# A change to a kernel

A Trainium2 kernel in Tile. Each change is traced through the code before it is run; then its result is given, and at the end why.

## The reference

~~~python
import jax, jax.numpy as jnp
from jax import lax
import numpy as np
D_MODEL = 2048
BATCH = 1
SEQ = 512
DEPTH = 1
N_META = 16
POOL_WIDTH = D_MODEL
POOL_WINDOWS = (2, 4, 8, 16)
POOL_GROUPS = len(POOL_WINDOWS)
POOL_GROUP_DIM = POOL_WIDTH // POOL_GROUPS
LRU_WIDTH = D_MODEL
LRU_HEAD_DIM = 256
LRU_HEADS = LRU_WIDTH // LRU_HEAD_DIM
CONV_WIDTH = 4
LRU_C = 8.0
D_FF = 4 * D_MODEL
NORM_EPS = 1e-6
IN_SPLITS = (POOL_WIDTH,
             POOL_WIDTH + LRU_WIDTH,
             POOL_WIDTH + 2 * LRU_WIDTH,
             POOL_WIDTH + 2 * LRU_WIDTH + D_MODEL)
IN_COLS = POOL_WIDTH + 2 * LRU_WIDTH + 2 * D_MODEL
kernel_name = "hybrid_pool_rglru_gated_block"
def rmsnorm(x, g):
    xf = x.astype(jnp.float32)
    y = xf * lax.rsqrt(jnp.mean(xf * xf, axis=-1, keepdims=True) + NORM_EPS)
    return (y * g.astype(jnp.float32)).astype(x.dtype)
def causal_window_mean(v, w):
    T = v.shape[1]
    c = lax.cumsum(v, axis=1)
    c_shift = jnp.pad(c, ((0, 0), (w, 0), (0, 0)))[:, :T]
    cnt = jnp.minimum(jnp.arange(1, T + 1), w).astype(jnp.float32)
    return (c - c_shift) / cnt[None, :, None]
def pool_mixer(v, pool_w, pool_scale):
    B, T, _ = v.shape
    vf = v.astype(jnp.float32)
    diffs = []
    for g, w in enumerate(POOL_WINDOWS):
        vg = vf[..., g * POOL_GROUP_DIM:(g + 1) * POOL_GROUP_DIM]
        diffs.append(causal_window_mean(vg, w) - vg)
    d = jnp.stack(diffs, axis=2)
    y = jnp.einsum('btgc,gcd->btgd', d, pool_w.astype(jnp.float32))
    y = y.reshape(B, T, POOL_WIDTH) * pool_scale.astype(jnp.float32)
    return y.astype(v.dtype)
def causal_depthwise_conv(x, w, b):
    y = lax.conv_general_dilated(
        x, w[:, None, :].astype(x.dtype), window_strides=(1,),
        padding=((CONV_WIDTH - 1, 0),),
        dimension_numbers=('NWC', 'WIO', 'NWC'),
        feature_group_count=x.shape[-1])
    return y + b.astype(x.dtype)
def rg_lru(xc, gate_a_w, gate_a_b, gate_x_w, gate_x_b, lam):
    B, T, W = xc.shape
    xf = xc.astype(jnp.float32)
    xh = xf.reshape(B, T, LRU_HEADS, LRU_HEAD_DIM)
    r = jax.nn.sigmoid(jnp.einsum('bthi,hij->bthj', xh, gate_a_w.astype(jnp.float32))
                       + gate_a_b.astype(jnp.float32)).reshape(B, T, W)
    i = jax.nn.sigmoid(jnp.einsum('bthi,hij->bthj', xh, gate_x_w.astype(jnp.float32))
                       + gate_x_b.astype(jnp.float32)).reshape(B, T, W)
    log_a = -LRU_C * r * jax.nn.softplus(-lam.astype(jnp.float32))
    a = jnp.exp(log_a)
    mult = jnp.sqrt(-jnp.expm1(2.0 * log_a))
    bt = mult * (i * xf)
    def combine(left, right):
        a1, b1 = left
        a2, b2 = right
        return a1 * a2, a2 * b1 + b2
    _, h = lax.associative_scan(combine, (a, bt), axis=1)
    return h.astype(xc.dtype)
def setup_inputs(seed: int = 0) -> dict:
    key = jax.random.key(seed)
    ks = jax.random.split(key, 20)
    f32 = jnp.float32
    x = jax.random.normal(ks[0], (BATCH, SEQ, D_MODEL), f32)
    meta_tokens = jax.random.normal(ks[1], (N_META, D_MODEL), f32)
    norm1_g = 1.0 + 0.02 * jax.random.normal(ks[2], (DEPTH, D_MODEL), f32)
    w_in = jax.random.normal(ks[3], (DEPTH, D_MODEL, IN_COLS), f32) * D_MODEL ** -0.5
    pool_w = jax.random.normal(ks[4], (DEPTH, POOL_GROUPS, POOL_GROUP_DIM, POOL_GROUP_DIM), f32) * POOL_GROUP_DIM ** -0.5
    pool_scale = 1.0 + 0.02 * jax.random.normal(ks[5], (DEPTH, POOL_WIDTH), f32)
    conv_w = jax.random.normal(ks[6], (DEPTH, CONV_WIDTH, LRU_WIDTH), f32) * CONV_WIDTH ** -0.5
    conv_b = 0.01 * jax.random.normal(ks[7], (DEPTH, LRU_WIDTH), f32)
    gate_a_w = jax.random.normal(ks[8], (DEPTH, LRU_HEADS, LRU_HEAD_DIM, LRU_HEAD_DIM), f32) * LRU_HEAD_DIM ** -0.5
    gate_a_b = 0.01 * jax.random.normal(ks[9], (DEPTH, LRU_HEADS, LRU_HEAD_DIM), f32)
    gate_x_w = jax.random.normal(ks[10], (DEPTH, LRU_HEADS, LRU_HEAD_DIM, LRU_HEAD_DIM), f32) * LRU_HEAD_DIM ** -0.5
    gate_x_b = 0.01 * jax.random.normal(ks[11], (DEPTH, LRU_HEADS, LRU_HEAD_DIM), f32)
    u = jax.random.uniform(ks[12], (DEPTH, LRU_WIDTH), f32, minval=0.9, maxval=0.999)
    s = u ** (1.0 / LRU_C)
    lru_lambda = jnp.log(s) - jnp.log1p(-s)
    w_out = jax.random.normal(ks[13], (DEPTH, D_MODEL, D_MODEL), f32) * D_MODEL ** -0.5
    norm2_g = 1.0 + 0.02 * jax.random.normal(ks[14], (DEPTH, D_MODEL), f32)
    mlp_w1 = jax.random.normal(ks[15], (DEPTH, D_MODEL, D_FF), f32) * D_MODEL ** -0.5
    mlp_w2 = jax.random.normal(ks[16], (DEPTH, D_FF, D_MODEL), f32) * D_FF ** -0.5
    final_g = 1.0 + 0.02 * jax.random.normal(ks[17], (D_MODEL,), f32)
    return {"x": x, "meta_tokens": meta_tokens, "norm1_g": norm1_g, "w_in": w_in,
            "pool_w": pool_w, "pool_scale": pool_scale, "conv_w": conv_w, "conv_b": conv_b,
            "gate_a_w": gate_a_w, "gate_a_b": gate_a_b, "gate_x_w": gate_x_w, "gate_x_b": gate_x_b,
            "lru_lambda": lru_lambda, "w_out": w_out, "norm2_g": norm2_g,
            "mlp_w1": mlp_w1, "mlp_w2": mlp_w2, "final_g": final_g}
def reference(x, meta_tokens, norm1_g, w_in, pool_w, pool_scale, conv_w, conv_b,
              gate_a_w, gate_a_b, gate_x_w, gate_x_b, lru_lambda, w_out, norm2_g,
              mlp_w1, mlp_w2, final_g):
    B = x.shape[0]
    meta = jnp.broadcast_to(meta_tokens[None].astype(x.dtype), (B, N_META, x.shape[-1]))
    h = jnp.concatenate([meta, x], axis=1)
    for l in range(DEPTH):
        u = rmsnorm(h, norm1_g[l])
        proj = u @ w_in[l]
        v_pool, v_lru, v_gelu, g_pool, g_lru = jnp.split(proj, IN_SPLITS, axis=-1)
        pool_out = pool_mixer(v_pool, pool_w[l], pool_scale[l])
        xc = causal_depthwise_conv(v_lru, conv_w[l], conv_b[l])
        lru_out = rg_lru(xc, gate_a_w[l], gate_a_b[l], gate_x_w[l], gate_x_b[l],
                         lru_lambda[l]) * jax.nn.gelu(v_gelu)
        merged = jax.nn.sigmoid(g_pool) * pool_out + jax.nn.sigmoid(g_lru) * lru_out
        h = h + merged @ w_out[l]
        u2 = rmsnorm(h, norm2_g[l])
        h = h + jnp.square(jax.nn.relu(u2 @ mlp_w1[l])) @ mlp_w2[l]
    out = rmsnorm(h, final_g)
    return out[:, N_META:]
_drawn_inputs = setup_inputs
def setup_inputs(seed=0):
    import zlib
    import numpy as np
    out = dict(_drawn_inputs(seed))
    spreads = {}
    factors = {'norm1_g': 4.827,
     'pool_scale': 17.268,
     'conv_b': 10.495,
     'gate_a_b': 200.0,
     'gate_x_b': 193.207,
     'norm2_g': 13.447,
     'final_g': 22.345}
    for name, (base, spread) in spreads.items():
        noise = np.random.default_rng([zlib.crc32(name.encode()), seed]).standard_normal(out[name].shape)
        drawn = base * np.exp(spread * noise) if base else spread * noise
        out[name] = __import__('jax').numpy.asarray(drawn.astype(out[name].dtype))
    for name, factor in factors.items():
        out[name] = (out[name] * factor).astype(out[name].dtype)
    return out
~~~

## The kernel

This version passes the check below. Parts that the changes do not touch are left out, as marked.

~~~python
import contextlib
from contextlib import ExitStack
import numpy as np
import concourse.bass as bass
import concourse.bacc as bacc
import concourse.tile as tile
from concourse import mybir
from concourse.bass_utils import run_bass_kernel_spmd
F32 = mybir.dt.float32
F32R = mybir.dt.float32r
AF = mybir.ActivationFunctionType
ALU = mybir.AluOpType
PSUM = bass.MemoryType.PSUM
P = 128
D = 2048
META = 16
SEQ = 512
T = META + SEQ
TH = T // 2
HS = SEQ // 2
KD = D // P
FF = 4 * D
HEADS = 8
EPS = 1e-6
CH = 1024
SW = 2 * T
XW = 576
B0 = META + HS
JS = 31
WIN = 8
ORDER = [(JS + q) % 8 for q in range(8)]
COLS = [c + 8 * a for c in range(8) for a in range(2)]
PARAMS = ["g1", "g2", "gf", "ps", "cb", "ab", "xb", "lam", "cw0", "cw1", "cw2", "cw3"]
class Weights:
    def __init__(self, nc, pool, sums, raw_bufs, bufs):
        self.nc, self.pool, self.bufs, self.ahead = nc, pool, bufs, bufs - 2
        self.raw_bufs = raw_bufs
        self.free = {"raw": raw_bufs, "w21": 0}
        self.loads, self.ops = [], []
        self.loaded = self.split = self.used = 0
        self.raw, self.parts = {}, {}
# ... lines 42 to 47 stand in the diff
        self.ops.append((k, [], [k]))
    def strassen(self, w11, w12, w21, w22, late=False):
        n = len(self.loads)
        if self.first_set is None:
            self.first_set = len(self.ops)
        src = {"a": w11, "b": w12, "c": w21, "d": w22}
        key = {x: n + i for i, x in enumerate("abcd" if late else "acdb")}
        self.loads += [(src[x], "w21" if x == "c" else "raw") for x in key]
        a, b, c, d = (key[x] for x in "abcd")
        s = ("s", n)
        ops = [
            (a, [], []),
            (s, [(s, c, d)], []),
            (s, [(s, s, a)], []),
            (b, [], []),
            (c, [(c, c, a)], [a, c]),
            (s, [(s, s, b)], [b, s]),
            (d, [], [d]),
        ]
        if late:
            ops.insert(1, ops.pop(3))
        self.ops += ops
# ... lines 70 to 72 left out
    def _load(self):
# ... lines 74 to 77 left out
        pool, bufs = (self.pool, self.raw_bufs) if tag == "raw" else (self.sums, 2)
        t = pool.tile([P, CH if tag == "raw" else SW], F32, tag=tag, name=f"{tag}{i}", bufs=bufs)[:, :n]
# ... lines 80 to 82 left out
        else:
            at = 0
# ... lines 85 to 87 left out
        self.raw[i] = t
        self.loaded += 1
        self.free[tag] -= 1
    def _split(self):
        i = self.split
        nc = self.nc
        key, sums, done = self.ops[i]
        for o, x, y in sums:
            while max(k for k in (x, y) if isinstance(k, int)) >= self.loaded:
                self._load()
            if o not in self.raw:
                t = self.sums.tile([P, SW], F32, tag="sum", name=f"sum{o[1]}", bufs=2)
                self.raw[o] = t[:, : self.raw[x].shape[-1]]
            with self.behind(i):
                nc.vector.tensor_tensor(self.raw[o], self.raw[x], self.raw[y], op=ALU.add)
        while isinstance(key, int) and key >= self.loaded:
            self._load()
        raw = self.raw[key]
        n = raw.shape[-1]
# ... lines 107 to 113 stand in the diff
            self.raw.pop(k)
            if isinstance(k, int):
                self.free[self.loads[k][1]] += 1
        self.split += 1
    def prefetch(self, loads=10**9):
# ... lines 119 to 123 left out
    def ready(self, splits):
        while self.split < min(splits, len(self.ops)):
            self._split()
            self.prefetch()
    def next(self):
        i = self.used
        self.ready(i + 1)
        self.used += 1
        return self.parts.pop(i)
    def advance(self):
        self.ready(self.used + self.ahead)
def build(ctx, tc, nc, xt_d, par_d, w_in_d, gate_d, pool_d, woa_d, wob_d, woc_d, w1_d, w2_d, w2t_d,
          out_d):
    V, S, G, PE = nc.vector, nc.scalar, nc.gpsimd, nc.tensor
    first = ctx.enter_context(tc.tile_pool(name="first", bufs=1))
    V.memset(first.tile([P, 32], F32, name="lead"), 0.0)
    wpool = ctx.enter_context(tc.tile_pool(name="wpool", bufs=1))
    const = ctx.enter_context(tc.tile_pool(name="const", bufs=1))
    late = ctx.enter_context(ExitStack())
    sums_pool = late.enter_context(tc.tile_pool(name="sums", bufs=1, side="right"))
    W = Weights(nc, wpool, sums_pool, 4, 4)
    dram = ctx.enter_context(tc.tile_pool(name="dram", bufs=1, space=bass.MemoryType.DRAM))
    par = const.tile([P, len(PARAMS) * KD], F32, name="par")
    def pv(name, c=None):
        j = PARAMS.index(name) * KD
        return par[:, j : j + KD] if c is None else par[:, j + c : j + c + 1]
    ones = const.tile([P, P], F32, name="ones")
# ... lines 151 to 154 left out
    scale = const.tile([P, T], F32, name="scale")
    PL = 16 * TH
# ... lines 157 to 161 left out
    def place(i, width=HS):
# ... lines 163 to 165 left out
        if i < 6:
            t, at = (a1, i * PL) if i < 4 else (a2, (i - 4) * 16 * HS)
# ... lines 168 to 172 left out
    def fill(i, src, n, width=HS):
# ... lines 174 to 178 left out
        elif i < 6:
            t, at = (a1, i * PL) if i < 4 else (a2, (i - 4) * 16 * HS)
# ... lines 181 to 187 left out
    def ux(k, part):
        at = (2 * k + part) * XW
        return a1[:, at : at + B0], a1[:, at + XW - HS : at + XW]
    def dsp_at(c):
        at = 16 * HS + 2 * (c % 4) * SEQ
        return tuple(a2[:, at + i * SEQ : at + (i + 1) * SEQ] for i in range(2))
    def merged(i):
        at = i // 2 * PL + 16 + i % 2 * 4 * SEQ
# ... lines 196 to 200 left out
    jobs = "V2_0 VL_2 VR_0 VL_3 GA_0 VP_2 GA_1 VP_3 VL_4 PW_0 VL_5 F_0 VP_4 GA_2 VP_5 F_1 VL_6 VP_6 F_2 VL_7"
    jobs += " VP_7 GA_3 F_3 VL_8 PW_1 VL_9 F_4 VP_8 GA_4 VP_9 VL_10 F_5 VP_10 VL_11 F_6 VP_11 GA_5 VL_12 PW_2 F_7"
    jobs += " VL_13 VP_12 GA_6 VP_13 VP_14 VL_14 VL_15 VP_15 GA_7 PW_3"
    jobs = [(j.split("_")[0], int(j.split("_")[1])) for j in jobs.split()]
# ... lines 205 to 254 left out
        V.tensor_tensor(t[1], t[0], lam, op=ALU.max)
        S.activation(t[2], t[1], AF.Sigmoid, scale=-1.0)
        V.tensor_scalar(t[3], t[2], -1.0, 2.0, op0=ALU.mult, op1=ALU.add)
        V.reciprocal(t[3], t[3])
        V.tensor_tensor(t[3], t[3], t[2], op=ALU.mult)
        V.tensor_tensor(t[2], t[3], t[3], op=ALU.mult)
# ... lines 261 to 264 left out
        V.scalar_tensor_tensor(p, p, 1.0, t[3], op0=ALU.add, op1=ALU.mult)
        V.tensor_scalar(t[0], t[0], 0.0, 4.0, op0=ALU.max, op1=ALU.mult)
        V.scalar_tensor_tensor(sp4, p, 8.0, t[0], op0=ALU.mult, op1=ALU.add)
# ... lines 268 to 272 left out
        V.tensor_tensor(tmp2, out, out, op=ALU.mult)
        V.tensor_tensor(tmp2, tmp2, tmp, op=ALU.mult)
        V.tensor_scalar(tmp2, tmp2, -0.5, 1.5, op0=ALU.mult, op1=ALU.add)
        V.tensor_tensor(out, out, tmp2, op=ALU.mult)
    h_sp = [dram.tile([P, 2 * SEQ], F32, name=f"hsp{k}") for k in range(8)]
    y_sp = [dram.tile([P, (7 if j < JS else 4) * HS], F32, name=f"ysp{j}") for j in range(32)]
    lr_sp, pl_sp = ([dram.tile([P, 2, SEQ], F32, name=f"{x}{c}") for c in range(8)] for x in ("lr", "pl"))
    m_sp = [dram.tile([P, 4 * SEQ], F32, name=f"msp{c}") for c in range(8)]
    f_sp = {r: dram.tile([P, 2, 8 * HS], F32, name=f"fsp_{r}") for r in ("x11", "t2", "x21", "t3", "x22", "t4")}
# ... lines 282 to 291 left out
    with ExitStack() as mx:
        ps2 = mx.enter_context(tc.tile_pool(name="ps2", bufs=4, space=PSUM))
        mp = mx.enter_context(tc.tile_pool(name="mp", bufs=1, side="right"))
        def tmp(name):
            return mp.tile([P, T + 3], F32, tag="g", name=name, bufs=8)
        def keep(name):
            return mp.tile([P, T + 3], F32, tag="xc", name=name, bufs=4)
# ... lines 299 to 304 left out
        nx = x_stage.enter_context(tc.tile_pool(name="nx", bufs=1))
        ssq = [nx.tile([P, T], F32, name=f"ssq{i}") for i in range(4)]
# ... lines 307 to 317 left out
        def tokens(t):
            return t[:, 512 - B0 : 512 + HS]
        def norm1():
# ... lines 321 to 326 left out
            rms_scale(scale, ssq[0], ssq[2], ssq[3])
        def products(ts, ws, ks):
            for (hi, lo), t in zip(ws, ts):
                for b, o in enumerate(cut(tokens(t))):
                    for k in ks:
                        s = slice(k % 8 * P, (k % 8 + 1) * P)
                        mm3(o, (hi[:, s], lo[:, s]), ux(k, 0)[b], ux(k, 1)[b], k == 0, k == KD - 1)
        def in_proj(name, n, head=None, side=2):
            ts = [psum_v(f"{name}{j}") for j in range(n)]
            for h in range(2):
                ws = [W.next() for _ in range(n)]
                step = 1 if n > 1 else side
                for k in range(8 * h, 8 * h + 8, step):
                    for i in range(step):
                        if head is not None:
                            head(k + i)
                    products(ts, ws, range(k, k + step))
# ... lines 344 to 349 stand in the diff
            S.activation(v[:, 3:], tokens(t), AF.Copy)
            pend.append((c, v))
        def job_V2(c):
            ts = in_proj("ps_v2", 2, split_x)
# ... lines 354 to 357 left out
        def job_VR(c):
            nonlocal a2
            ts = in_proj("ps_vr", 2, lambda k: norm1() if k == 4 else None)
            x_stage.close()
            pool = ends.enter_context(tc.tile_pool(name="a2", bufs=1, reuse_waits="tile"))
            a2 = pool.tile([P, 42 * HS], F32R, name="a2")
            softplus4()
            for i, v in pend:
                V.tensor_tensor(v[:, 3:], v[:, 3:], scale, op=ALU.mult)
# ... lines 367 to 378 left out
        def conv(c, v):
            x = xc[c] = keep(f"xc{c}")[:, :T]
            S.activation(x, v[:, 3 : 3 + T], AF.Identity, scale=pv("cw3", c), bias=pv("cb", c))
            for j in (2, 1, 0):
                V.scalar_tensor_tensor(x, v[:, j : j + T], pv(f"cw{j}", c), x,
                                       op0=ALU.mult, op1=ALU.add)
            t = sums_pool.tile([P, SW], F32R, tag=("sum", "w21")[c % 2], name=f"xs{c}", bufs=2)
            hi, lo = xs[c] = t[:, :T], t[:, T:]
            S.activation(hi, x, AF.Copy)
            V.tensor_tensor(lo, x, hi.bitcast(F32), op=ALU.subtract)
        def job_GA(hd):
            hi, lo = W.next()
            pt = {}
            for gate in range(2):
                for co in range(2):
                    t = psum_v(f"ga{hd}{gate}{co}")
                    for b, o in enumerate(cut(tokens(t))):
                        for ci in range(2):
                            at = gate * 512 + ci * 256 + co * P
# ... lines 398 to 407 stand in the diff
                e = e1[co] = tmp(f"e{hd}{co}")[:, :T]
                S.activation(e, r, AF.Exp, scale=sp8[:, c : c + 1])
                S.activation(r, r, AF.Tanh, scale=sp4[:, c : c + 1])
                S.activation(e, e, AF.Copy, bias=1.0)
            for co in range(2):
                r, e = pt[0, co], e1[co]
                n = tmp(f"n{hd}{co}")[:, :T]
# ... lines 415 to 421 stand in the diff
                V.scalar_tensor_tensor(m, m, -0.5, n, op0=ALU.mult, op1=ALU.mult)
                G.tensor_tensor(i, i, xc[c], op=ALU.mult)
                V.tensor_tensor(i, i, m, op=ALU.mult)
# ... lines 425 to 431 stand in the diff
        def job_VP(c):
            t, = in_proj(f"ps_vp{c}_", 1)
            evac_VP(c, t)
        def evac_VP(c, t):
            v = tmp(f"pv{c}")[:, :T]
            V.tensor_tensor(v, tokens(t), scale, op=ALU.mult)
            w, win = 2 << (c // 4), 1
            s, lo = v, 0
            while win < w:
                n = tmp(f"pw{c}_{win}")
                lo += win
                G.tensor_tensor(n[:, lo:T], s[:, lo:T], s[:, lo - win : T - win], op=ALU.add)
                s, win = n, 2 * win
            d = tmp(f"pd{c}")[:, :SEQ]
            V.scalar_tensor_tensor(d, s[:, META:T], 1.0 / w, v[:, META:], op0=ALU.mult,
                                   op1=ALU.subtract)
            hi, lo = dsp_at(c)
            S.activation(hi, d, AF.Copy)
            V.tensor_tensor(lo, d, hi.bitcast(F32), op=ALU.subtract)
        def job_PW(g):
            for m in range(4):
                c = 4 * g + m
                if m % 2 == 0:
                    hi, lo = W.next()
                t = psum_v(f"ps_pw{c}")[:, :SEQ]
                for k in range(4):
                    at = k * 256 + (m % 2) * P
                    dh, dl = dsp_at(k)
# ... lines 460 to 468 stand in the diff
                G.dma_start(x, xt_d[:, kk, META:])
                V.scalar_tensor_tensor(x, x, pv("g1", kk), scale[:, META:], op0=ALU.mult, op1=ALU.mult)
            (x11, x12), (x21, x22), (t1, t2) = ((x[:, :HS], x[:, HS:]) for x in (a, b, t))
            V.tensor_tensor(t1, x11, x12, op=ALU.subtract)
            V.scalar_tensor_tensor(t2, x22, -1.0, t1, op0=ALU.mult, op1=ALU.subtract)
            put_hl(t1, *place(4)[k])
            for r, x in (("x11", x11), ("t2", t2), ("x21", x21)):
# ... lines 476 to 481 left out
        def put_hl(x, hi, lo):
            S.activation(hi, x, AF.Copy)
            V.tensor_tensor(lo, x, hi.bitcast(F32), op=ALU.subtract)
        spills = [0]
        def spill(x, dst, k):
            at = 32 * HS + spills[0] % 5 * SEQ
            spills[0] += 1
            t = a2[:, at : at + SEQ]
            put_hl(x, t[:, :HS], t[:, HS:])
            G.dma_start(dst[:, :, k * HS : (k + 1) * HS], blocks(t.bitcast(F32)))
        table = {"V2": job_V2, "VR": job_VR, "VL": job_VL, "GA": job_GA, "VP": job_VP,
                 "PW": job_PW, "F": job_F}
        for kind, i in jobs:
            table[kind](i)
            if (kind, i) == ("VP", 15):
                for q, r in ((0, "x11"), (1, "t2"), (2, "x21"), (6, "t3")):
                    fill(q, f_sp[r], slice(0, 8))
                fill(3, f_sp["x22"], slice(0, 8), TH)
            elif (kind, i) == ("GA", 7):
                W.free["w21"] = 2
        fill(5, f_sp["t4"], slice(0, 8))
    ps = ctx.enter_context(tc.tile_pool(name="psm", bufs=8, space=PSUM, reuse_waits="tile"))
# ... lines 504 to 512 stand in the diff
                mm3(o, (w[0][:, s], w[1][:, s]), *xs[k], first and k == 0, k == len(xs) - 1)
        def product(o, r, first):
            xs = operand(r)
# ... lines 516 to 522 stand in the diff
                S.activation(q5, B, AF.Copy)
        if head is not None:
            first = [(o, W.next(), r) for o, r in ((A, "x11"), (C, "x21"), (B, "t1"))]
            for o, w, r in first:
                tiles(o, w, operand(r), range(7), True)
            head()
            for o, w, r in first:
                tiles(o, w, operand(r), range(7, 8), True)
            after("x11")
            after("t1")
            W.advance()
# ... lines 534 to 541 stand in the diff
            with tc.issue_after(copied.ins):
                between()
        W.advance()
        if head is None:
            product(C, "x21", True)
            after("x21")
            W.advance()
        product(A, "t3", False)
        if head is not None:
            middle()
            after("x21")
        put("22", A, q5)
# ... lines 554 to 559 stand in the diff
        product(A, "t4", False)
# ... lines 561 to 572 stand in the diff
            for i in n:
                xs = jobs[i](r)
                for k, x in enumerate(xs):
                    s = slice((base[i] + k) * P, (base[i] + k + 1) * P)
                    mm3(os[i], (hi[:, s], lo[:, s]), *x, first and k == 0, k == len(xs) - 1)
        def put(c, os, zs):
            for i in n:
                puts[i](c, os[i], zs[i])
        def copy(os, xs):
            return [S.activation(o, x, AF.Copy) for o, x in zip(os, xs)][-1]
        product(A, "x11", True)
        copy(p1, A)
        W.advance()
        product(B, "t1", True)
        copy(q5[:1], B)
        W.advance()
        product(A, "t2", False)
        with tc.issue_after(copy(u2, A).ins):
# ... lines 591 to 598 stand in the diff
        W.advance()
        product(B, "x22", False)
        put("12", B, u2)
        W.advance()
        product(A, "t4", False)
        put("21", A, (None, None))
        W.advance()
# ... lines 606 to 612 stand in the diff
            elif z is None:
                S.activation(o, x, AF.Copy, scale=-1.0)
            else:
                V.scalar_tensor_tensor(o, x, -1.0, z, op0=ALU.mult, op1=ALU.subtract)
        return put
    X = {r: place(i, TH if r == "x22" else HS) for r, i in (
        ("x11", 0), ("t2", 1), ("x21", 2), ("x22", 3), ("t1", 4), ("t4", 5), ("t3", 6))}
    with tc.tile_pool(name="gp", bufs=1, side="right", reuse_waits="tile") as gp:
        for c in range(8):
            lm, pl = (gp.tile([P, 2 * SEQ], F32, tag=x, name=f"{x}{c}") for x in ("lm", "pl"))
            G.dma_start(lm, lr_sp[c].rearrange("p a s -> p (a s)"))
            G.dma_start(pl, pl_sp[c].rearrange("p a s -> p (a s)"))
            def gate(seg):
                z = gp.tile([P, 2 * SEQ], F32, tag="z", name=f"z{seg}{c}", bufs=2)
                strassen(f"{seg}{c}", X.get, put_plain(z))
# ... lines 628 to 634 left out
            V.scalar_tensor_tensor(w, w, 1.0 / 0.044715, z, op0=ALU.add, op1=ALU.mult)
            S.activation(w, w, AF.Sigmoid, scale=1.5957691216057308 * 0.044715)
            V.tensor_tensor(z, z, w, op=ALU.mult)
            V.tensor_tensor(lm, lm, z, op=ALU.mult)
            z = gate("gp")
            S.activation(z, z, AF.Sigmoid)
            V.tensor_tensor(z, z, pl, op=ALU.mult)
            V.tensor_tensor(lm, lm, z, op=ALU.add)
            w = gp.tile([P, 2 * SEQ], F32, tag="w", name=f"mh{c}")
            S.activation(w.bitcast(F32R), lm, AF.Copy)
            V.tensor_tensor(lm.bitcast(F32R), lm, w, op=ALU.subtract)
            G.dma_start(m_sp[c][:, : 2 * SEQ], w)
            G.dma_start(m_sp[c][:, 2 * SEQ :], lm)
    for i in range(8):
        G.dma_start(merged(i), m_sp[i].bitcast(F32R).rearrange("p (a s) -> p a s", a=4))
    X = {r: place(i, TH if r == "t2" else HS) for r, i in (
# ... lines 651 to 658 stand in the diff
            m = merged(ch // 2)
            mm3(t, (hi[:, at + j * P : at + (j + 1) * P], lo[:, at + j * P : at + (j + 1) * P]),
                m[:, ch % 2], m[:, 2 + ch % 2], ch == 0, ch == KD - 1)
    def load_x(p):
        h = wo.tile([P, 2, SEQ], F32, tag="h", name=f"h{p}", bufs=2)
        for a in range(2):
            G.dma_start(h[:, a], xt_d[:, p + 8 * a, META:])
        return h
# ... lines 667 to 675 stand in the diff
            V.tensor_tensor(ssq, x[:, 0], x[:, 1], op=ALU.add)
        else:
            for a in range(2):
                V.tensor_tensor(ssq, ssq, x[:, a], op=ALU.add)
    def pre_scale(n):
        t = bank("s", "", SEQ)
        PE.matmul(t, ones, ssq, start=True, stop=True, skip_group_check=True)
        V.tensor_scalar(s2, t, KD / (2 * n) / D, EPS, op0=ALU.mult, op1=ALU.add)
        S.activation(v2, s2, AF.Sqrt)
        tc.keep_in_program_order(S.preload_act_table_set("natural_log_exp_and_others"))
        V.reciprocal(s2, v2)
        V.scalar_tensor_tensor(v2, s2, 1.0 / D, s2, op0=ALU.mult, op1=ALU.mult)
    def scaled(p):
        return wo.tile([P, 2, SEQ], F32, tag="hs", name=f"hs{p}")
    def put_hl(x, hi, lo):
        S.activation(hi, x, AF.Copy)
        V.tensor_tensor(lo, x, hi.bitcast(F32), op=ALU.subtract)
    def forms(p, h, u):
# ... lines 694 to 696 left out
        x11, x12, x21, x22 = (u[:, a, b * HS : (b + 1) * HS] for a in range(2) for b in range(2))
# ... lines 698 to 700 left out
        V.tensor_tensor(t1, x11, x12, op=ALU.subtract)
        put_hl(t1, *X["t1"][p])
        V.scalar_tensor_tensor(t2, x22, -1.0, t1, op0=ALU.mult, op1=ALU.subtract)
        rest = [("t2", t2), ("t3", x12), ("x22", x22), ("t4", x11)]
# ... lines 705 to 720 left out
    for ch in range(KD):
        hi, lo = W.next()
# ... lines 723 to 742 left out
    def half(t, i):
        hi, lo = W.next()
# ... lines 745 to 764 left out
    for i in range(2):
# ... lines 766 to 769 left out
        for q in (2 * i, 2 * i + 1):
            hi, lo = W.next()
            for k in range(4):
                wo_products(ts7, hi, lo, 4 * q + k, 2 * k * P)
            W.advance()
            refill(q)
    W.ready(W.used + 3)
    def head():
        finish_h(7, h7, ts7)
        u = scaled(7)
        second = forms(7, h7, u)
        x = wo.tile([P, 2, SEQ], F32, tag="h", name="sq7", bufs=2)
# ... lines 782 to 803 stand in the diff
        return slice(i * HS, (i + n) * HS)
    def shift(pool, name, n=8):
        V.memset(pool.tile([P, n], F32, name=name), 0.0)
    slots, early, n = {}, late.enter_context(ExitStack()), 14 * HS
    gaps = {1: 16, 2: 40, 3: 16, 7: 40, 8: 16, 0: 40}
    places = {i: a[:, q * step : q * step + n + gaps.get(i, 0)]
              for a, held, step in ((a1, (1, 2, 3, 7, 8), n + 64), (a2, (4, 5, 6), n)) for q, i in enumerate(held)}
    def load_slot(j, queue):
        if j < JS:
            s = slots[j] = places[j % (WIN + 1)]
            queue.dma_start(s[:, : 7 * HS].bitcast(F32), y_sp[j])
    def slot(j, r):
        s, a = slots[j], slice(0, 6 * HS) if r is None else at(r)
        h = 13 * HS + gaps.get(j % (WIN + 1), 0) if r == "x11" else 7 * HS + a.start
        return s[:, h : h + a.stop - a.start], s[:, a]
    def split_slot(j):
        if j < JS:
            for r in (None, "x11"):
                hi, lo = slot(j, r)
                S.activation(hi, lo.bitcast(F32), AF.Copy)
                V.tensor_tensor(lo, lo.bitcast(F32), hi.bitcast(F32), op=ALU.subtract)
# ... lines 825 to 827 left out
    last = {"t3": lambda: load_slots(1, 2), "x22": lambda: split_slot(1), "t4": lambda: split_slot(2)}
    for j in range(32):
        if j:
            y = yp.tile([P, 4 * HS], F32, tag="y", name=f"y{j}")
        if j == 1:
            s0 = early.enter_context(tc.tile_pool(name="s0", bufs=1, side="right", reuse_waits="tile"))
            places[0] = s0.tile([P, 14 * HS + 40], F32R, name="slot0")
            shift(s0, "shift0", 32)
        def of(r, n=1):
            c = at(r, n)
            return y[:, c.start - 4 * HS : c.stop - 4 * HS]
        def put(c, x, z):
# ... lines 840 to 845 stand in the diff
            elif c[0] == "2":
                n = int(c[1]) - 1
                V.scalar_tensor_tensor(o, o if n else x, 0.0, rho[:, n * HS : (n + 1) * HS],
# ... lines 849 to 855 stand in the diff
                nc.gpsimd.dma_start(y_sp[j], y)
            continue
        nc.gpsimd.dma_start(y_sp[j][:, 4 * HS :], y[:, : 3 * HS])
        x21, x22, x11, x12 = (of(r) for r in ("x21", "x22", "x11", "x12"))
        tt = yp.tile([P, 4 * HS], F32, tag="t", name=f"t{j}")
        t1, t2, t3, t4 = (tt[:, at(r)] for r in ("t1", "t2", "t3", "t4"))
        V.tensor_tensor(t1, x11, x12, op=ALU.subtract)
        V.tensor_tensor(t3, x22, x12, op=ALU.subtract)
        V.scalar_tensor_tensor(t2, x22, -1.0, t1, op0=ALU.mult, op1=ALU.subtract)
        V.scalar_tensor_tensor(t4, t2, -1.0, x21, op0=ALU.mult, op1=ALU.subtract)
        nc.gpsimd.dma_start(y_sp[j][:, : 4 * HS], tt)
    load_slots(3, 4)
    nc.gpsimd.dma_start(y_sp[31], y)
    def pair(q):
# ... lines 870 to 888 stand in the diff
            load_slot(t + 1, nc.gpsimd)
        if t == JS + 2:
            ends.close()
            hp = ctx.enter_context(tc.tile_pool(name="hp2", bufs=1, reuse_waits="tile"))
            ht = hp.tile([P, KD // 2, 2, 2, HS], F32, name="acc")
            for q in (2, 0, 1, 3, 4, 5, 6, 7):
                nc.gpsimd.dma_start(pair(q), h_sp[ORDER[q]])
        if t >= JS + 2:
            for x, e in zip(g, es):
                V.tensor_tensor(pair(x - JS), pair(x - JS), e, op=ALU.add)
        if t == JS + 2:
            fs, free = [], slots[25]
            for i, m in enumerate(range(2 * JS, 64)):
                yl, fh, fl = (free[:, (3 * i + x) * SEQ : (3 * i + x + 1) * SEQ] for x in range(3))
                nc.gpsimd.dma_start(yl.bitcast(F32), y_sp[m // 2][:, slice(0, SEQ) if m % 2 else slice(SEQ, 2 * SEQ)])
                fs.append((fh, fl))
                def split_last(yl=yl.bitcast(F32), fh=fh, fl=fl):
                    S.activation(fh, yl, AF.Copy)
                    V.tensor_tensor(fl, yl, fh.bitcast(F32), op=ALU.subtract)
                last.append(split_last)
        if t == JS + 3:
            while last:
# ... lines 911 to 917 stand in the diff
    def total(i, xs):
        t = ps.tile([P, 512], F32, tag="ps", name=f"ps_n3_{i}")[:, :HS]
        for k, x in enumerate(xs):
            PE.matmul(t, ones, x, start=k == 0, stop=k == len(xs) - 1, skip_group_check=True)
        return t
    def root(i, t):
        w = yp.tile([P, 4 * HS], F32, tag="yt"[i], name=f"r3_{i}")
        a, b, y, z = (w[:, k * HS : (k + 1) * HS] for k in range(4))
        S.activation(b, t, AF.Ln, bias=eps, scale=1.0 / D)
        S.activation(y, b, AF.Exp, scale=-0.5)
        V.tensor_scalar(a, t, 1.0 / D, EPS, op0=ALU.mult, op1=ALU.add)
        V.tensor_tensor(b, y, y, op=ALU.mult)
        V.scalar_tensor_tensor(b, b, -0.5, a, op0=ALU.mult, op1=ALU.mult)
        r = ps.tile([P, 512], F32, tag="ps", name=f"ps_r3_{i}")[:, :HS]
        for o in (r, z)[: 1 + i]:
            V.scalar_tensor_tensor(o, b, 1.5, y, op0=ALU.add, op1=ALU.mult)
# ... lines 934 to 945 left out
    for i in range(2):
        sums, alone = [], []
        for m in range(KD):
            if i == 0 and m % 4 == 0:
                parts.append(W.next())
            hi, lo = parts[m // 4]
# ... lines 952 to 983 left out
def kernel(x, meta_tokens, norm1_g, w_in, pool_w, pool_scale, conv_w, conv_b, gate_a_w, gate_a_b,
# ... lines 985 to 988 left out
    xt = np.concatenate([arr(meta_tokens), arr(x)[0]], axis=0).T.reshape(KD, P, T)
    cols = [arr(v).reshape(KD, P) for v in (
        norm1_g, norm2_g, final_g, pool_scale, conv_b, gate_a_b, gate_x_b, lru_lambda)]
    cols += [arr(conv_w)[0, j].reshape(KD, P) for j in range(4)]
    gates = np.stack([arr(gate_a_w)[0], arr(gate_x_w)[0]], axis=1)
    w2 = arr(mlp_w2)[0]
    wo = arr(w_out)[0].reshape(KD, P, KD, P)[COLS]
    arrays = {
        "xt": c(xt.transpose(1, 0, 2)),
        "par": c(np.concatenate(cols, axis=0).T),
        "w_in": c(arr(w_in)[0].reshape(KD, P, 80, P).transpose(2, 1, 0, 3)).reshape(80, P, D),
        "gate": c(gates.reshape(HEADS, 2, 2, P, 256).transpose(0, 3, 1, 2, 4)).reshape(HEADS, P, CH),
        "poolw": c(arr(pool_w)[0].reshape(4, 4, P, 2, 256).transpose(0, 3, 2, 1, 4)).reshape(8, P, CH),
        "woa": c(wo[:, :, COLS[:6]].reshape(KD, P, 6 * P)),
        "wob": c(wo[:, :, COLS[6:14]].reshape(2, 8, P, 8, P).transpose(3, 0, 2, 1, 4)).reshape(8, 2, P, CH),
# ... lines 1004 to 1010 stand in the diff
    ins = [nc.dram_tensor(n, a.shape, F32, kind="ExternalInput").ap() for n, a in arrays.items()]
    out = nc.dram_tensor("out", (KD // 2, 2, P, 2 * HS), F32, kind="ExternalOutput").ap()
    with tile.TileContext(nc) as tc, ExitStack() as ctx:
        build(ctx, tc, nc, *ins, out)
    r = run_bass_kernel_spmd(nc, [arrays], core_ids=[0])
    got = np.asarray(r.results[0]["out"])
    h = np.empty((KD, P, SEQ), np.float32)
# ... lines 1018 to 1022 stand in the diff
~~~

## The check

Each version is built for the chip and then run in the instruction-level simulator with its race detector on. The run must end, and the outputs must be finite and agree with the reference within bounds. A version can fail by a data race, a semaphore race, a deadlock, NaN or inf, wrong values, a read of memory that it has not written, or a refusal by the build. The simulator fills memory that was never written with NaN and refuses most reads of bytes that still belong to an earlier tile. Tile gives a tile its slot at its first write; tiles of one tag take their slots in the order in which the code first writes them, while other ready work may be reordered; a deadlock over slots is found when the kernel is built.

## Change 1, to the kernel above

~~~diff
--- before.py
+++ after.py
@@ -42,6 +42,7 @@
         self.sums = sums
         self.first_set = None
         self.behind = lambda i: contextlib.nullcontext()
+        self.hold = None
     def chunk(self, src):
         k = len(self.loads)
         self.loads.append((src, "raw"))
@@ -107,7 +108,8 @@
         hi = self.pool.tile([P, CH], F32R, tag="whi", name=f"whi{i}", bufs=self.bufs)[:, :n]
         lo = self.pool.tile([P, CH], F32R, tag="wlo", name=f"wlo{i}", bufs=self.bufs)[:, :n]
         for s in self._cuts(i, n):
-            nc.scalar.activation(hi[:, s], raw[:, s], AF.Copy)
+            with self.hold(i) if self.hold else contextlib.nullcontext():
+                nc.scalar.activation(hi[:, s], raw[:, s], AF.Copy)
             nc.vector.tensor_tensor(lo[:, s], raw[:, s], hi[:, s].bitcast(F32), op=ALU.subtract)
         self.parts[i] = (hi, lo)
         for k in done:
@@ -344,6 +346,8 @@
                 W.advance()
             return ts
         xc, xs, pend = {}, {}, []
+        for i in range(2):
+            keep(f"turn{i}")
         def early(c, t):
             v = keep(f"v{c}")
             V.memset(v[:, :3], 0.0)
@@ -398,10 +402,20 @@
                             xh, xl = (cut(x)[b] for x in xs[2 * hd + ci])
                             mm3(o, (hi[:, at : at + P], lo[:, at : at + P]), xh, xl, ci == 0, ci == 1)
                     s = tmp(f"gs{hd}{gate}{co}")[:, :T]
-                    S.activation(s, tokens(t), AF.Sigmoid,
-                                 bias=pv("ab" if gate == 0 else "xb", 2 * hd + co))
+                    opened = S.activation(s, tokens(t), AF.Sigmoid,
+                                          bias=pv("ab" if gate == 0 else "xb", 2 * hd + co))
                     pt[gate, co] = s
+            if hd == HEADS - 1:
+                W.hold = lambda i: (tc.issue_after(opened.ins) if i == W.first_set
+                                    else contextlib.nullcontext())
+                W.ready(W.first_set + 2)
             W.advance()
+            if hd == HEADS - 1:
+                rest.append(lambda: lru(hd, pt))
+            else:
+                lru(hd, pt)
+        rest = []
+        def lru(hd, pt):
             e1 = {}
             for co in range(2):
                 c, r = 2 * hd + co, pt[0, co]
@@ -415,7 +429,9 @@
                 V.scalar_tensor_tensor(n, r, 1.0, e, op0=ALU.add, op1=ALU.mult)
                 V.scalar_tensor_tensor(n, n, -4.0, e, op0=ALU.add, op1=ALU.mult)
                 e1[co] = n
-                S.activation(r, r, AF.Sqrt)
+                root = S.activation(r, r, AF.Sqrt)
+                if hd == HEADS - 1 and co == 0:
+                    W.root = root
             for co in range(2):
                 c = 2 * hd + co
                 m, i, n = pt[0, co], pt[1, co], e1[co]
@@ -425,7 +441,8 @@
                 V.tensor_scalar(n, n, -0.5, -1.0, op0=ALU.mult, op1=ALU.add)
                 x = xc.pop(c)
                 scan = V.tensor_tensor_scan(x, n, i, 0.0, op0=ALU.mult, op1=ALU.add)
-                G.dma_start(lr_sp[c % 8][:, c // 8, :], x[:, META:])
+                queue = nc.sync if hd == HEADS - 1 else G
+                queue.dma_start(lr_sp[c % 8][:, c // 8, :], x[:, META:])
             if hd == HEADS - 1:
                 W.behind = lambda i: (tc.issue_after(scan.ins) if 1 < i - W.first_set < 21
                                       else contextlib.nullcontext())
@@ -460,9 +477,13 @@
                     mm3s([t], (hi[:, at : at + P], lo[:, at : at + P]), [dh], [dl], k == 0, k == 3)
                 if m % 2 == 1:
                     W.advance()
-                z = tmp(f"po{c}")[:, :SEQ]
+                z = (keep if g == 3 else tmp)(f"po{c}")[:, :SEQ]
                 S.activation(z, t, AF.Copy, scale=pv("ps", c))
-                G.dma_start(pl_sp[c % 8][:, c // 8, :], z)
+                queue = nc.sync if g == 3 else G
+                queue.dma_start(pl_sp[c % 8][:, c // 8, :], z)
+            if rest:
+                W.ready(W.first_set + 4)
+                rest.pop()()
         def job_F(k):
             a, b, t = (tmp(f"f{x}{k}")[:, :SEQ] for x in "abt")
             for x, kk in ((a, k), (b, k + 8)):
@@ -504,9 +525,13 @@
     def bank(name, j, n=HS):
         return ps.tile([P, 512], F32, tag="ps", name=f"ps_{name}{j}")[:, :n]
     ep = late.enter_context(tc.tile_pool(name="ep", bufs=1, side="right", reuse_waits="tile"))
-    def strassen(name, operand, put, between=None, head=None, middle=None, hooks={}):
+    def strassen(name, operand, put, between=None, head=None, middle=None, norm=None, hooks={}):
         A, B, C = (bank(x, name) for x in "ABC")
-        p1, u2, q5 = (ep.tile([P, HS], F32, tag=x, name=f"{x}_{name}") for x in ("p1", "u2", "q5"))
+        q5 = ep.tile([P, HS], F32, tag="q5", name=f"q5_{name}")
+        if name == "gl0":
+            p1, u2 = scale[:, :HS], scale[:, HS:SEQ]
+        else:
+            p1, u2 = (ep.tile([P, HS], F32, tag=x, name=f"{x}_{name}") for x in ("p1", "u2"))
         def tiles(o, w, xs, ks, first):
             for k in ks:
                 s = slice(k * P, (k + 1) * P)
@@ -516,7 +541,12 @@
             tiles(o, W.next(), xs, range(len(xs)), first)
         def after(r):
             if r == "x11":
-                S.activation(p1, A, AF.Copy)
+                done = S.activation(p1, A, AF.Copy)
+                if name == "gl0":
+                    tc.add_manual_dep(W.root.ins, done.ins.name,
+                                      mybir.DependencyInfo(mybir.DependencyClass.NoSync, mybir.DependencyReason.DATA),
+                                      reason="order")
+                return done
             elif r == "x21":
                 put("11", C, p1)
             else:
@@ -534,8 +564,9 @@
         else:
             for o, r in ((A, "x11"), (B, "t1")):
                 product(o, r, True)
-                after(r)
-                W.advance()
+                done = after(r)
+                with tc.issue_after(done.ins) if name == "gl0" and r == "x11" else contextlib.nullcontext():
+                    W.advance()
         product(A, "t2", False)
         copied = S.activation(u2, A, AF.Copy)
         if between is not None:
@@ -554,6 +585,8 @@
         hooks.get("t3", int)()
         W.advance()
         product(B, "x22", False)
+        if norm is not None:
+            norm()
         put("12", B, u2)
         hooks.get("x22", int)()
         W.advance()
@@ -561,12 +594,11 @@
         put("21", A, None)
         hooks.get("t4", int)()
         W.advance()
-    def strassen_pair(names, jobs, es, between):
+    def strassen_pair(names, jobs, puts, between):
         n = range(2)
         base = (0, len(jobs[0]("x11")))
         A, B, C = ([bank(x, name) for name in names] for x in "ABC")
-        puts = [put_plain(e, True) for e in es]
-        spare = {"p1": scale[:, :HS], "u2": scale[:, HS:SEQ], "q5": es[1][:, 3 * HS :]}
+        spare = {"p1": scale[:, :HS], "u2": scale[:, HS:SEQ], "q5": scale[:, :HS]}
         p1, u2, q5 = ([ep.tile([P, HS], F32, tag=x, name=f"{x}_{names[0]}"), spare[x]] for x in ("p1", "u2", "q5"))
         def product(os, r, first):
             hi, lo = W.next()
@@ -591,8 +623,8 @@
             between()
         W.advance()
         product(C, "x21", True)
+        put("11", C, p1)
         copy(q5[1:], B[1:])
-        put("11", C, p1)
         W.advance()
         product(A, "t3", False)
         put("22", A, q5)
@@ -606,7 +638,7 @@
     def put_plain(e, by_half=False):
         def put(c, x, z):
             a, b = int(c[0]) - 1, int(c[1]) - 1
-            n = a + 2 * b if by_half else 2 * a + b
+            n = 1 - a + 2 * b if by_half else 2 * a + b
             o = e[:, n * HS : (n + 1) * HS]
             if c[0] == "1":
                 V.tensor_tensor(o, x, z, op=ALU.add)
@@ -651,8 +683,10 @@
         ("t2", 0), ("t3", 1), ("x22", 2), ("t4", 3), ("x11", 4), ("t1", 5), ("x21", 6))}
     wo_stage = ExitStack()
     wo = wo_stage.enter_context(tc.tile_pool(name="wo", bufs=1, side="right", reuse_waits="tile"))
-    ssq = wo.tile([P, SEQ], F32, name="ssq2")
-    v2 = wo.tile([P, SEQ], F32, name="v2")
+    norm_stage = ExitStack()
+    rs = norm_stage.enter_context(tc.tile_pool(name="rs", bufs=1, reuse_waits="tile"))
+    ssq = rs.tile([P, SEQ], F32, name="ssq2")
+    v2 = rs.tile([P, SEQ], F32, name="v2")
     s2 = scale[:, :SEQ]
     def wo_products(ts, hi, lo, ch, at):
         for j, t in enumerate(ts):
@@ -667,9 +701,9 @@
     def finish_h(p, h, ts):
         for a in range(2):
             V.tensor_tensor(h[:, a], ts[a], h[:, a], op=ALU.add)
-        for b in range(2):
-            dst = h_sp[p][:, b * SEQ : (b + 1) * SEQ].rearrange("p (a s) -> p a s", a=2)
-            G.dma_start(dst, h[:, :, b * HS : (b + 1) * HS])
+        for a in range(2):
+            dst = h_sp[p].rearrange("p (b a s) -> p b a s", a=2, b=2)[:, :, 1 - a]
+            G.dma_start(dst, h[:, a].rearrange("p (b s) -> p b s", b=2))
     def square_h(p, h, x):
         S.activation(x, h, AF.Square)
         if p == 0:
@@ -782,22 +816,25 @@
         second()
         square_h(7, h7, x)
     rho = scale[:, :SEQ]
+    scaled_later = []
     yp = y = None
     def middle():
         nonlocal yp, y
-        t = bank("r", "", SEQ)
-        PE.matmul(t, ones, ssq, start=True, stop=True, skip_group_check=True)
-        V.scalar_tensor_tensor(rho, t, EPS * D, v2, op0=ALU.add, op1=ALU.mult)
         wo_stage.close()
         yp = late.enter_context(tc.tile_pool(name="yp", bufs=1, side="right", reuse_waits="tile"))
         y = yp.tile([P, 4 * HS], F32, tag="y", name="y0")
-        with tc.tile_pool(name="rp", bufs=1, side="right", reuse_waits="tile") as pool:
-            a, b = (pool.tile([P, SEQ], F32, name=f"r2{x}") for x in "ab")
-            S.activation(b, rho, AF.Ln)
-            S.activation(a, b, AF.Exp, scale=-0.5)
-            V.tensor_tensor(b, a, a, op=ALU.mult)
-            V.scalar_tensor_tensor(b, b, -0.5, rho, op0=ALU.mult, op1=ALU.mult)
-            V.scalar_tensor_tensor(rho, b, 1.5, a, op0=ALU.add, op1=ALU.mult)
+    def norm2():
+        t = bank("r", "", SEQ)
+        PE.matmul(t, ones, ssq, start=True, stop=True, skip_group_check=True)
+        a, b = ssq, v2
+        V.scalar_tensor_tensor(rho, t, EPS * D, v2, op0=ALU.add, op1=ALU.mult)
+        S.activation(b, rho, AF.Ln)
+        S.activation(a, b, AF.Exp, scale=-0.5)
+        V.tensor_tensor(b, a, a, op=ALU.mult)
+        V.scalar_tensor_tensor(b, b, -0.5, rho, op0=ALU.mult, op1=ALU.mult)
+        V.scalar_tensor_tensor(rho, b, 1.5, a, op0=ALU.add, op1=ALU.mult)
+        norm_stage.close()
+        scaled_later.pop()()
     SLOT = ["t2", "t4", "t3", "t1", "x21", "x22", "x11", "x12"]
     def at(r, n=1):
         i = SLOT.index(r)
@@ -840,6 +877,9 @@
             o = of("x" + c)
             if z is not None:
                 V.tensor_tensor(o, x, z, op=ALU.add)
+            if (j, c) == (0, "22") and z is not None:
+                scaled_later.append(lambda: put(c, o, None))
+                return
             if c == "12":
                 o = of("x11", 2)
                 V.scalar_tensor_tensor(o, o, 0.0, rho, op0=ALU.max, op1=ALU.mult)
@@ -849,7 +889,7 @@
                                        op0=ALU.min, op1=ALU.mult)
         if j == 4:
             load_slot(0, nc.gpsimd)
-        strassen(j, X.get, put, **{0: dict(head=head, middle=middle), 8: dict(between=lambda: split_slot(0)), 31: dict(hooks=last)}.get(j, {}))
+        strassen(j, X.get, put, **{0: dict(head=head, middle=middle, norm=norm2), 8: dict(between=lambda: split_slot(0)), 31: dict(hooks=last)}.get(j, {}))
         S.activation(y, y, AF.Square)
         if j >= JS:
             if j < 31:
@@ -870,19 +910,25 @@
         return ht[:, q].rearrange("p b a s -> p (b a s)")
     def of_slots(t):
         return lambda r: [slot(j, r) for j in slots_of(t)]
+    def adding(e, p):
+        put = put_plain(e, True)
+        def put_and_add(c, x, z):
+            put(c, x, z)
+            at = {"22": slice(HS, 3 * HS), "12": slice(3 * HS, 4 * HS), "21": slice(0, HS)}.get(c)
+            if at:
+                nc.gpsimd.dma_start(h_sp[p][:, at], e[:, at], accum_op=ALU.add)
+        return put_and_add
     last = []
     for n, g in enumerate(groups):
         t = g[0]
         if len(g) > 1:
             es = [yp.tile([P, 2 * SEQ], F32, tag="ty"[i], name=f"e{x}") for i, x in enumerate(g)]
-            strassen_pair([f"b{x}" for x in g], [of_slots(x) for x in g], es,
-                          lambda: split_slot(n + 3))
+            puts = [adding(e, x % WIN) if t < JS + 2 else put_plain(e, True) for e, x in zip(es, g)]
+            strassen_pair([f"b{x}" for x in g], [of_slots(x) for x in g], puts, lambda: split_slot(n + 3))
         else:
             es = [yp.tile([P, 2 * SEQ], F32, tag="yt"[t % 2], name=f"e{t}")]
-            strassen(f"b{t}", of_slots(t), put_plain(es[0], True), between=lambda: split_slot(t))
-        if t < JS + 2:
-            for x, e in zip(g, es):
-                nc.gpsimd.dma_start(h_sp[x % WIN], e, accum_op=ALU.add)
+            put = adding(es[0], t % WIN) if t < JS + 2 else put_plain(es[0], True)
+            strassen(f"b{t}", of_slots(t), put, between=lambda: split_slot(t))
         if n < 4:
             load_slot(n + 5, nc.gpsimd)
         elif t >= WIN:
@@ -911,7 +957,7 @@
                 last.pop()()
     early.close()
     def chan(i):
-        return ORDER[i // 2] + 8 * (i % 2)
+        return ORDER[i // 2] + 8 * (1 - i % 2)
     n = 64 - 2 * JS
     eps = hp.tile([P, 1], F32, name="eps")
     V.memset(eps, EPS)
@@ -1004,7 +1050,7 @@
         "woc": c(wo[:, :, COLS[14:]].reshape(4, 4, P, 2, P).transpose(0, 2, 1, 3, 4)).reshape(4, P, CH),
         "w1": c(arr(mlp_w1)[0].reshape(KD, P, 64, P).transpose(2, 1, 0, 3)).reshape(64, P, D),
         "w2": c(w2[: JS * 256].reshape(JS, 2, P, KD, P).transpose(3, 1, 2, 0, 4)).reshape(KD, 2, P, JS * P),
-        "w2t": c(w2[JS * 256 :].reshape(2, P, 2, 8, P).transpose(3, 2, 1, 0, 4)[ORDER]
+        "w2t": c(w2[JS * 256 :].reshape(2, P, 2, 8, P).transpose(3, 2, 1, 0, 4)[ORDER][:, ::-1]
                  .reshape(4, 2, 2, P, 2, P).transpose(0, 3, 1, 2, 4, 5)).reshape(4, P, CH),
     }
     nc = bacc.Bacc("TRN2", target_bir_lowering=False, num_devices=1)
@@ -1018,5 +1064,5 @@
     for q in range(KD // 2):
         for a in range(2):
             for b in range(2):
-                h[ORDER[q] + 8 * a, :, b * HS : (b + 1) * HS] = got[q, b, :, a * HS : (a + 1) * HS]
+                h[ORDER[q] + 8 * a, :, b * HS : (b + 1) * HS] = got[q, b, :, (1 - a) * HS : (2 - a) * HS]
     return c(h.reshape(D, SEQ).T).reshape(1, SEQ, D)
~~~

### Trace

**Step 1. The hunks in order.**
- `Weights`: new `hold`, wrapping the ScalarE copies into `whi`.
- `keep(f"turn{i}")`: two tiles of tag "xc" that are never written.
- `job_GA`: keeps `opened`, sets `W.hold`, calls `W.ready(W.first_set + 2)`; head 7's second half becomes `lru`, run from `rest`.
- `lru`: records `W.root`; head 7 stores through `nc.sync`.
- `job_PW`: group 3 stages in "xc" and stores through `nc.sync`, then `W.ready(W.first_set + 4)` and `lru`.
- `strassen`: `gl0` puts p1 and u2 in `scale`; one manual edge, one `issue_after`, and a `norm` hook.
- `strassen_pair`: takes `puts`; q5's spare moves to `scale[:, :HS]`; `put("11")` precedes the q5 copy.
- `put_plain(by_half)`, `finish_h`, `chan`, `w2t`, host unpack: the row half is flipped.
- `ssq`, `v2` move to pool "rs"; the norm moves from `middle` to `norm2`; put "22" of j=0 is deferred.
- `adding`: three accumulating DMAs per e in place of one.

**Step 2. Weight slots under the earlier `ready`.** Let GA_7 use op u. PW_3 then takes u+1 and u+2, which puts `first_set` at u+3, provided nothing else is queued between. `ready(first_set + 2)` splits through u+4. Live `whi` tiles are u+1 to u+4, four of `bufs=4`; u+4 takes u's slot, and u's matmuls are already in the code. After PW_3, `ready(first_set + 4)` splits through u+6, with u+3 to u+6 live, again four, and the older ones already consumed. No slot waits on an instruction that comes later.

**Step 3. Is w21 loaded before it is free?** `W.free["w21"] = 2` runs only after GA_7 returns, while the first `ready` runs inside it. With `late=True` the first two ops are a and b, both "raw". With `late=False`, op 1 sums c and d and would load w21 inside GA_7. The call that chooses `late` for the first set is left out. The tag's earlier users in slot terms are `xs14` and `xs15`, whose last readers are GA_7's matmuls, emitted before the `ready`; so even an early load waits only on earlier work. The count could then be off by one, but no printed line shows that happening.

**Step 4. Tag "xc" across PW_3.** The deferred `lru` still needs xc14 and xc15, two of four slots. v14 and v15 end with `conv`. po12 and po13 take the two remaining slots, and po14 and po15 wait for their predecessors' stores on `nc.sync`. Slots come from a free pool at first write, so po13 need not take the slot of xc14. Does `turn` hold a slot? It has no first write, so it has none. Tag "g" holds four `gs` tiles through PW_3, then two e and two n in `lru`: eight of `bufs=8`.

**Step 5. Scheduling edges for a cycle.** `hold` places the copy of `first_set` behind `opened`, a sigmoid that depends only on GA_7's matmuls and bias; those use op u, earlier. The manual edge puts `W.root`, the head-7 Sqrt of co=0, behind gl0's p1 copy. That Sqrt depends on GA_7's sigmoids and a Tanh, all emitted before. Then `issue_after(done.ins)` holds the following splits behind the p1 copy, which needs only the product of `first_set`, already split. `after("t1")` returns None, but `done.ins` is evaluated only when `r == "x11"`, where `return done` stands. `W.behind` is now set after ops through `first_set+3` are split, so those sums simply lose an edge. All edges but the manual one point forward, and that one closes no cycle, since gl0's p1 copy does not depend on the Sqrt.

**Step 6. gl0 using `scale`.** Printed readers of `scale` in the mixer are the `scale` multiplies in `evac_VP`, `job_F` and VR, all before GA_7's tail in `jobs`. `lru` uses sp4 and sp8, not `scale`. `scale` stays one allocated tile, so the later write is ordered after those reads. u2 at HS:512 fits inside T=528, and `pre_scale` rewrites the range later.

**Step 7. Shared spare in the pair.** p1[1] and q5[1] are both `scale[:, :HS]`. Sequence: copy p1; copy q5[0]; u2; C product; `put("11", C, p1)`; then `copy(q5[1:], B[1:])`. The p1 read precedes the q5 write in program order, so the overlap is tracked as a write after read. B[1] still holds only t1, because `product(B, "x22", False)` follows. `put("22", A, q5)` comes after. The rho contents are dead once the j loop is done.

**Step 8. Flipped layout.** `n = 1 - a + 2*b` gives 21→0, 11→1, 22→2, 12→3. The puts run 11, 22, 12, 21. At "22", columns HS:3HS (11 and 22) are both complete; "12" adds 3HS:4HS; "21" adds 0:HS. Each column is added once. `finish_h` writes `b*SEQ + (1-a)*HS`, the same map; source and destination are both [P, 2, HS]. The accumulates come from gpsimd, as the Trainium skill's DMA page requires. That page warns that an accumulate beside another access of the same bytes loses writes; the three ranges are disjoint, and repeat visits to one `h_sp` tile are ordered by Tile's tracking.

**Step 9. The readers of that layout.** `pair(q)` flattens "b a s", so position a' is channel `ORDER[q] + 8*(1 - a')`, which `chan` now says. `w2t` after the transpose is (8, a, P, m, P); `[:, ::-1]` reverses a alone, matching. The host reads `got[..., (1-a)*HS:(2-a)*HS]` for channel +8a, consistent with storing a' order. The final loop's body is left out. Main `w2` columns feed products named 11 to 22, with unchanged operands.

**Step 10. norm2 and the deferred put.** In j=0: `middle()` makes y; `put("11")` adds without rho; `put("22", A, q5)` adds into o, then appends a lambda and returns. After the x22 product, `norm2` computes rho, reads v2 before Ln overwrites it, and reads ssq in the matmul before Exp overwrites it. The lambda calls put with z None, skips the deferral, and scales o in place with rho's second half. `put("12")` and "21" then use rho. A's bank is read by the add before t4 accumulates; Tile orders that. Bank r is a fourth live at most, out of eight.

**Step 11. Space and pool order.** "rs" holds 2×2 KiB taken out of "wo". Once yp is open, "rs" stands in for the 4 KiB "rp", so no growth. It is on the left side and closes in `norm2`, before `ends.close()`; wo and yp are on the right. Left-out lines could open a left pool between, but none is printed.

**Step 12. Weighing.** No printed line carries a failure. The riskiest new access is q5[1] over p1[1] in `scale`, closed by `put("11", C, p1)` standing before `copy(q5[1:], B[1:])`. The remaining risk is a slot deadlock at "xc" with the deferred `lru`, closed by free-pool allocation. The forecast is that it passes.

Verdict before the run: it passes the check (chance of passing: 77 in 100).

### Result

The version passed the check.

## Why change 1 passed

A near version gave wrong values:

~~~text
output 0 (1, 512, 2048): relative error 8.610e-02 (under 2e-2 is asked for); farthest at (0, 454, 1619): -28.75791358947754 for -5.521051406860352
~~~

From that version to this one (the hunks that bear on the fault; 12 others are left out):

~~~diff
--- before.py
+++ after.py
@@ -845,4 +878,7 @@
             if z is not None:
                 V.tensor_tensor(o, x, z, op=ALU.add)
+            if (j, c) == (0, "22") and z is not None:
+                scaled_later.append(lambda: put(c, o, None))
+                return
             if c == "12":
                 o = of("x11", 2)
~~~

The change could most easily break in y0's second row half. `norm2` now runs after `product(B, "x22", False)`, yet `put("22", A, q5)` is emitted before it, and that put multiplies by `rho`, which is `scale[:, :SEQ]`. Before `norm2` writes `rho`, those bytes still hold `s2` from `pre_scale`.

The lines that keep it right are `scaled_later.append(lambda: put(c, o, None))` with its `return`, and `scaled_later.pop()()` after the last write of `rho`. The second call passes z as None, so it skips both the add and the deferral and scales `o` in place with `rho[:, n * HS : (n + 1) * HS]` for n = 1.

The near version already has the `norm` hook but lacks those lines. Its "22" block for j = 0 is therefore scaled by the stale `s2`: written memory, finite, ordered by Tile, but the wrong factor. That fits the message: no NaN and no refusal, a relative error of 8.610e-02, and the worst point at token 454, in the second half of 512 (HS = 256), the half that the "22" block feeds. The 12 other hunks are not printed; that they play no further part in the wrong values is likely, but no run isolates them.

On a chip. No chip run of this version is shown, and a pass in the simulator leaves that open.

The trace in hindsight. Step 10 decided it: it follows the deferred "22" put past `norm2`, and the near version's error shows what that deferral prevents. Step 12 ranks another access riskiest, "q5[1] over p1[1]"; the printed part of the near diff does not touch that pair.

Step 3 is false where it says that the earlier users of tag "w21" are `xs14` and `xs15`: `tag=("sum", "w21")[c % 2]` gives "w21" to odd c only, so they are `xs13` and `xs15`. Their last readers, the matmuls of GA_6 and GA_7, still come before the `ready`, so the step's conclusion stands. 

Step 3 left `late` for the first set open; step 9 rested on the left-out final loop, and step 11 on left-out pool openings. The pass shows that none of these breaks this version in the simulator, and neither does step 2's assumption about queued ops or step 4's doubt over "xc" slots.

To carry over. When the computation of a scale factor is moved later in a kernel that keeps it in a reused buffer, list every use emitted before the new write, and check that each is deferred until after it; a use left behind reads finite stale values.
